# A change to a kernel

A Trainium2 kernel in Tile. Each change is traced through the code before it is run; then its result is given, and at the end why.

## The inputs

From the reference program:

~~~python
D_MODEL = 1024
BATCH = 1
SEQ = 1024
DEPTH = 1
DEC_BATCH = 8
DEC_SEQ = 16
PAST_LEN = 512
CHUNK = 64
MIX_WIDTH = D_MODEL
DN_WIDTH = MIX_WIDTH // 2
DN_HEADS = 4
DN_HEAD_DIM = DN_WIDTH // DN_HEADS
CONV_WIDTH = 4
CONV_CH = 3 * DN_WIDTH
POOL_WIDTH = MIX_WIDTH - DN_WIDTH
POOL_WINDOWS = (2, 4, 8, 16)
POOL_GROUPS = len(POOL_WINDOWS)
POOL_GROUP_DIM = POOL_WIDTH // POOL_GROUPS
POOL_HIST = max(POOL_WINDOWS) - 1
D_FF = 2816
N_IN = 4 * DN_WIDTH + 2 * DN_HEADS + POOL_WIDTH
EPS = 1e-6
kernel_name = "hybrid_deltanet_pool_macaron_step"
_drawn_inputs = setup_inputs
def setup_inputs(seed: int = 0) -> dict:
    key = jax.random.key(seed)
    ks = jax.random.split(key, 24)
    f32 = jnp.float32
    nrm = lambda k, shape, s: jax.random.normal(k, shape, f32) * s
    dt = jnp.exp(jax.random.uniform(ks[10], (DEPTH, DN_HEADS), f32, np.log(1e-3), np.log(1e-1)))
    return {
        "x_prompt": nrm(ks[0], (BATCH, SEQ, D_MODEL), 1.0),
        "x_sample": nrm(ks[1], (DEC_BATCH, DEC_SEQ, D_MODEL), 1.0),
        "state_delta": nrm(ks[2], (DEPTH, DEC_BATCH, DN_HEADS, DN_HEAD_DIM, DN_HEAD_DIM), 0.05),
        "state_conv": nrm(ks[3], (DEPTH, DEC_BATCH, CONV_WIDTH - 1, CONV_CH), 1.0),
        "state_pool": nrm(ks[4], (DEPTH, DEC_BATCH, POOL_HIST, POOL_WIDTH), 1.0),
        "norm_ffn1": 1.0 + nrm(ks[5], (DEPTH, D_MODEL), 0.02),
        "w_ffn1_gate": nrm(ks[6], (DEPTH, D_MODEL, D_FF), D_MODEL ** -0.5),
        "w_ffn1_up": nrm(ks[7], (DEPTH, D_MODEL, D_FF), D_MODEL ** -0.5),
        "w_ffn1_down": nrm(ks[8], (DEPTH, D_FF, D_MODEL), D_FF ** -0.5),
        "norm_mix": 1.0 + nrm(ks[9], (DEPTH, D_MODEL), 0.02),
        "w_in": nrm(ks[11], (DEPTH, D_MODEL, N_IN), D_MODEL ** -0.5),
        "conv_w": nrm(ks[12], (DEPTH, CONV_WIDTH, CONV_CH), CONV_WIDTH ** -0.5),
        "a_log": jnp.log(jax.random.uniform(ks[13], (DEPTH, DN_HEADS), f32, 1.0, 16.0)),
        "dt_bias": dt + jnp.log(-jnp.expm1(-dt)),
        "o_norm": 1.0 + nrm(ks[14], (DEPTH, DN_HEAD_DIM), 0.02),
        "w_pool": nrm(ks[15], (DEPTH, POOL_GROUPS, POOL_GROUP_DIM, POOL_GROUP_DIM), POOL_GROUP_DIM ** -0.5),
        "pool_scale": 1.0 + nrm(ks[16], (DEPTH, POOL_WIDTH), 0.02),
        "w_out": nrm(ks[17], (DEPTH, MIX_WIDTH, D_MODEL), MIX_WIDTH ** -0.5),
        "norm_ffn2": 1.0 + nrm(ks[18], (DEPTH, D_MODEL), 0.02),
        "w_ffn2_gate": nrm(ks[19], (DEPTH, D_MODEL, D_FF), D_MODEL ** -0.5),
        "w_ffn2_up": nrm(ks[20], (DEPTH, D_MODEL, D_FF), D_MODEL ** -0.5),
        "w_ffn2_down": nrm(ks[21], (DEPTH, D_FF, D_MODEL), D_FF ** -0.5),
        "norm_final": 1.0 + nrm(ks[22], (D_MODEL,), 0.02),
    }
def setup_inputs(seed=0):
    import zlib
    import numpy as np
    out = dict(_drawn_inputs(seed))
    spreads = {}
    factors = {'norm_ffn1': 4.562,
     'o_norm': 8.0,
     'pool_scale': 5.667,
     'norm_ffn2': 8.0,
     'norm_final': 2.812}
    for name, (base, spread) in spreads.items():
        noise = np.random.default_rng([zlib.crc32(name.encode()), seed]).standard_normal(out[name].shape)
        drawn = base * np.exp(spread * noise) if base else spread * noise
        out[name] = __import__('jax').numpy.asarray(drawn.astype(out[name].dtype))
    for name, factor in factors.items():
        out[name] = (out[name] * factor).astype(out[name].dtype)
    return out
~~~

## The kernel

This version passes the check below. Parts that the changes do not touch are left out, as marked.

~~~python
from contextlib import ExitStack
import concourse.bass as bass
import concourse.tile as tile
from concourse import mybir
from concourse._compat import with_exitstack
F32 = mybir.dt.float32
F32R = mybir.dt.float32r
AF = mybir.ActivationFunctionType
ALU = mybir.AluOpType
AX = mybir.AxisListType
P = 128
PRIO = 0
D = 1024
KT = D // P
DFF = 2816
NF = DFF // P
SEQ = 1024
NB, NS = 8, 16
TOK = SEQ + NB * NS
NH = 4
EPS = 1e-6
CHUNKS = [(0, 512), (512, 320), (832, 320)]
HIST = 15
WINS = (2, 4, 8, 16)
C_ID, C_TRI, C_STRIL, C_TRIS, C_STRILS, C_BLK, C_M16, C_M32, C_M64, C_NBLK, C_LOW, C_LOWS = [i * P for i in range(12)]
C_E16 = 12 * P
C_IND = C_E16 + 16
C_REC = C_IND + 8
C_END = C_REC + 64
@with_exitstack
def trunk(ctx: ExitStack, tc: tile.TileContext, xin, s0, convst, poolst, cm_in, vec_in, small_in,
# ... lines 32 to 34 left out
    V, A, G, T, SY = nc.vector, nc.scalar, nc.gpsimd, nc.tensor, nc.sync
    class Products:
        t = 0.0
        def put(self, r, time):
            self.t += time
        def matmul(self, out, lhs, rhs, **k):
            n = 1
            for d in out.shape[1:]:
                n *= d
            self.put(nc.tensor.matmul(out, lhs, rhs, **k),
                     n / 2400 + .003 if lhs.dtype == F32R else max(n, lhs.shape[-1]) / 600)
        def transpose(self, out, lhs, rhs):
            self.put(nc.tensor.transpose(out, lhs, rhs), out.shape[-1] / 1200)
    T = Products()
    const = ctx.enter_context(tc.tile_pool(name="const", bufs=1, side="left"))
    psum = ctx.enter_context(tc.tile_pool(name="psum", bufs=2, space=bass.MemoryType.PSUM))
    main = ctx.enter_context(tc.tile_pool(name="main", bufs=1, side="left"))
    uid = [0]
    def nm(s):
        uid[0] += 1
        return f"{s}_{uid[0]}"
    def pt(tag, shape=None):
        t = psum.tile([P, 512], F32, tag=tag, name=nm("ps_" + tag))
        return t
    vec = const.tile([P, 32 + 48 + 8 + 1], F32, tag="vec", name="vec")
    SY.dma_start(vec, vec_in)
    ident = const.tile([P, P], F32, tag="ident", name="ident")
    ones = const.tile([P, P], F32, tag="ones", name="ones")
    V.memset(ones, 1.0)
    epst = const.tile([P, 1], F32, tag="epst", name="epst")
# ... lines 65 to 67 left out
    SIZE = {f"A{i}": 2048 for i in range(7)} | {f"B{i}": 2560 for i in range(7)} | {f"R{i}": 1024 for i in range(4)}
    SIZE |= {"Q": 2048} | {f"O{i}": 1024 for i in range(7)}
    SIZE |= {f"x{c}{i}": KT // 2 * n for c, (_, n) in enumerate(CHUNKS) for i in range(2)}
    def region(tag, dt=F32):
        return main.tile([P, SIZE[tag]], dt, tag=tag, name=nm(tag))
    for tag in SIZE:
        region(tag)
    X = [None] * 3
    def x_new(c):
        X[c] = [region(f"x{c}{i}").rearrange("p (k n) -> p k n", k=KT // 2) for i in range(2)]
    def x_dma(c, dram, back=False):
        o, n = CHUNKS[c][0] * KT, KT // 2 * CHUNKS[c][1]
        for i in range(2):
            t, d = X[c][i].rearrange("p k n -> p (k n)"), dram[:, o + i * n:o + (i + 1) * n]
            SY.dma_start(d if back else t, t if back else d)
    def xk(c, k):
        return X[c][k // 4][:, k % 4, :]
    class Slots:
        def __init__(self):
            self.mem, self.n = {}, {}
        def place(self, t, *items):
            o = 0
            for tag, cols, bufs in items:
                for _ in range(bufs):
                    self.mem.setdefault(tag, []).append(t[:, o:o + cols])
                    o += cols
            assert o <= t.shape[-1], (o, items)
        def get(self, tag, *dims, slot=None):
            ring = self.mem[tag]
            if slot is None:
                slot = self.n.get(tag, 0)
                self.n[tag] = slot + 1
            size = 1
            for d in dims:
                size *= d
            t = ring[slot % len(ring)][:, :size]
            if len(dims) == 2:
                t = t.rearrange("p (a b) -> p a b", a=dims[0])
            if len(dims) == 3:
                t = t.rearrange("p (a b c) -> p a b c", a=dims[0], b=dims[1])
            return t
    W = {}
    pending = []
    def pace(ins):
        if pending:
            with tc.issue_after(ins):
                pending.pop(0)()
    def weights(raws, splits):
        W.update(raws=raws, splits=splits, i=0)
    def load_unit(src, e=None):
        i = W["i"]
        W["i"] += 1
        m = src.shape[-1]
        raw = region(W["raws"][i % len(W["raws"])])[:, :m]
        pace(SY.dma_start(raw, src).ins)
        hi, lo = [region(t, F32R)[:, :m] for t in W["splits"][i % len(W["splits"])]]
        A.copy(hi, raw)
        (e or V).tensor_sub(lo, raw, hi.bitcast(F32))
        return [t.rearrange("p (k c) -> p k c", c=P) for t in (hi, lo)]
    def load_mix(src, kind):
        with tc.high_priority(offset=300):
            return load_unit(src, G if kind in "o" else V)
    def mm3(out, whi, wlo, mhi, mlo, start, stop):
        T.matmul(out, whi, mhi, start=start, stop=False)
        T.matmul(out, whi, mlo, start=False, stop=False)
        T.matmul(out, wlo, mhi, start=False, stop=stop)
    def rstd_parts(c, tmp, r, fast=True):
        o, n = CHUNKS[c]
        acc = None
        for k in range(KT):
            s = tmp("nacc" if k == 0 else "nsq")[:, :n]
            A.activation(s, xk(c, k), AF.Square)
            if acc is None:
                acc = s
            else:
                V.tensor_add(acc, acc, s)
        if fast:
            yield
            yield from rstd_rest(n, acc, r)
        else:
            ss = pt("d")[:, :n]
            T.matmul(ss, ones, acc, start=True, stop=True)
            A.activation(r, ss, AF.Sqrt, bias=epst, scale=1.0 / D)
            V.reciprocal(r, r)
    def rstd_rest(n, acc, r):
        at = [min(i, n - P) for i in range(0, n, P)]
# ... lines 154 to 156 left out
        rt = const.tile([P, 4], F32, tag="rt", name=nm("rt"), bufs=3)[:, :len(at)]
# ... lines 158 to 163 left out
        A.copy(r, pr)
    def rstd_of(c, tmp, r, fast):
        for _ in rstd_parts(c, tmp, r, fast):
            pass
        return r
    def scale_split(c, wi, hi, lo):
        for k in range(KT):
            w = vec[:, wi * 8 + k:wi * 8 + k + 1]
            A.mul(hi[k], xk(c, k), w)
            V.scalar_tensor_tensor(lo[k], xk(c, k), w, hi[k].bitcast(F32), ALU.mult, ALU.subtract)
    def h_tiles(c):
        n = CHUNKS[c][1]
        t = [region(f"A{i}", F32R).rearrange("p (k n) -> p k n", n=n) for i in range(4)]
        return [[t[2 * j + k // 4][:, k % 4, :] for k in range(KT)] for j in range(2)]
    PAIRS = ((256, "A", (0, 0)), (320, "B", (1, 2)))
    STEPS = "B11 B21 T2 T1 T3 T4 B22".split()
    def halves(p):
        n, _, cs = PAIRS[p]
        return [[X[c][i][:, :, j * n:(j + 1) * n] if p == 0 else X[c][i] for i in range(2)] for j, c in enumerate(cs)]
    def operands(p, wi, RS):
        n, reg, cs = PAIRS[p]
        ns = Slots()
        op, turn = {}, [0]
        def split(name, src):
            t = region(f"{reg}{STEPS.index(name)}", F32R)[:, :8 * n].rearrange("p (s k n) -> p s k n", s=2, k=4)
            A.copy(t[:, 0], src)
            turn[0] += 1
            e = V if (name in ("B11", "T1") if RS else turn[0] % 2) else G
            e.tensor_sub(t[:, 1], src, t[:, 0].bitcast(F32))
            op[name] = [[t[:, s, k, :] for k in range(4)] for s in range(2)]
        def norm(c):
            m = CHUNKS[c][1]
            r = RS.get(c)
            if r is None:
                if not ns.mem:
                    ns.place(region(f"{reg}6"), ("nacc", 512, 1), ("nsq", 512, 2), ("r", 512, 1))
                r = ns.get("r", m)
                for _ in rstd_parts(c, lambda tag: ns.get(tag, 512), r):
                    yield op
            for k in range(KT):
                V.scalar_tensor_tensor(xk(c, k), xk(c, k), vec[:, wi * 8 + k:wi * 8 + k + 1], r, ALU.mult, ALU.mult)
                if k == 3:
                    yield op
            yield op
        (l1, l2), (r1, r2) = halves(p)
        for c in cs[:1 + p]:
            yield from norm(c)
        split("B11", l1)
        V.tensor_sub(l1, l1, r1)
        yield op
        split("T1", l1)
        yield op
        split("B21", l2)
        V.tensor_sub(r1, r2, r1)
        yield op
        split("B22", r2)
        yield op
        V.scalar_tensor_tensor(r2, l1, -1.0, r2, ALU.mult, ALU.subtract)
        split("T2", r2)
        yield op
        split("T3", r1)
        yield op
        V.scalar_tensor_tensor(l2, r2, -1.0, l2, ALU.mult, ALU.subtract)
        split("T4", l2)
        yield op
    def plain(f, units, cs, H, RS, fs, gk):
        g, u = units
        for c in cs:
            n = CHUNKS[c][1]
            pg, pu = pt("a")[:, :n], pt("b")[:, :n]
            for ps, (whi, wlo) in ((pg, g), (pu, u)):
                for k in range(KT):
                    mm3(ps, whi[:, k, :], wlo[:, k, :], H[c][0][k], H[c][1][k], k == 0, k == KT - 1)
            sg, su, go = fs.get("sg", n), fs.get("su", n), fs.get("go", 2, n)
            V.tensor_mul(sg, pg, RS[c])
            A.activation(sg, sg, AF.Silu)
            V.tensor_mul(su, pu, RS[c])
            V.tensor_mul(sg, sg, su)
            A.copy(go[:, 0], sg)
            G.tensor_sub(go[:, 1], sg, go[:, 0].bitcast(F32))
            SY.dma_start(gk[c][f].rearrange("p (s n) -> p s n", s=2), go.bitcast(F32))
    def gate_up(p, op, fs, wg, wu, gk, beside=lambda f: None):
        n, _, cs = PAIRS[p]
        gs = Slots()
        if p == 0:
            gs.place(region("x00"), ("p1", n, 2), ("c2", n, 2), ("c3", n, 2), ("sum", 512, 1))
            gs.place(region("x01", F32R), ("go", 4 * n, 2))
        else:
            gs.place(region("x10"), ("p1", n, 2), ("c2", n, 2))
            gs.place(region("x11"), ("c3", n, 2), ("sum", 512, 1))
            for i in range(2):
                gs.place(region(f"x2{i}", F32R), ("go", 4 * n, 1))
        for i in range(4):
            gs.place(region(f"R{i}"), ("raw", 1024, 1))
        gs.place(region("Q"), ("raw", 1024, 1), ("s", 512, 2))
        ring = [0]
        def piece(*src, more=None):
            t = region(f"O{ring[0] % 7}", F32R)
            ring[0] += 1
            hi, lo = t[:, :512], t[:, 512:]
            if len(src) == 2:
                t = gs.get("s", 512)
                G.tensor_add(t, *src)
                src = [t]
            src = src[0]
            if more:
                G.tensor_add(more[0], src, more[1])
            A.copy(hi, src)
            V.tensor_sub(lo, src, hi.bitcast(F32))
            return [x.rearrange("p (k c) -> p k c", k=4) for x in (hi, lo)]
        def product(ps, w, name, start=True, stop=True):
            (whi, wlo), (hhi, hlo) = w, op[name]
            for k in range(4):
                T.matmul(ps, whi[:, k, :], hhi[k], start=start and k == 0, stop=False, skip_group_check=True)
                T.matmul(ps, whi[:, k, :], hlo[k], start=False, stop=False, skip_group_check=True)
                T.matmul(ps, wlo[:, k, :], hhi[k], start=False, stop=stop and k == 3, skip_group_check=True)
        def load(f):
            raws = gs.get("raw", 1024), gs.get("raw", 1024)
            SY.dma_start(raws[0], wg[f])
            pace(SY.dma_start(raws[1], wu[f]).ins)
            return [r[:, i * 512:(i + 1) * 512] for r in raws for i in range(2)]
        def early(f):
            g1, g2, u1, u2 = w = load(f)
            be = pt("c")[:, :n]
            sm = gs.get("sum", 512)
            product(be, piece(u1, u2, more=(sm, g1)), "T1")
            c3 = gs.get("c3", n)
            A.mul(c3, be, -1.0)
            return w, c3, sm
        def keep(f, j, go, src):
            A.copy(go[:, 2 * j], src)
            G.tensor_sub(go[:, 2 * j + 1], src, go[:, 2 * j].bitcast(F32))
            d = gk[cs[j]][f].rearrange("p (s n) -> p s n", s=2)
            SY.dma_start(d[:, :, j * n:(j + 1) * n] if p == 0 else d, go[:, 2 * j:2 * j + 2].bitcast(F32))
        def tail(f, u2, al, p1, go):
            product(al, piece(u2), "T4", False, True)
            V.scalar_tensor_tensor(p1, al, -1.0, p1, ALU.mult, ALU.mult)
            keep(f, 0, go, p1)
        last = nxt = None
        for i, f in enumerate(fs):
            al, ga = pt("a")[:, :n], pt("b")[:, :n]
            p1, c2, go = gs.get("p1", n), gs.get("c2", n), gs.get("go", 4, n)
            if i == 0:
                nxt = early(f)
            (g1, g2, u1, u2), c3, sm = nxt
            product(al, piece(g1), "B11", True, True)
            A.copy(p1, al)
            product(ga, piece(g2), "B21")
            V.tensor_add(p1, p1, ga)
            A.activation(p1, p1, AF.Silu)
            if last:
                tail(*last)
            product(al, piece(sm), "T2", False, True)
            V.tensor_sub(c2, al, c3)
            de = pt("d")[:, :n]
            product(de, piece(sm, g2), "B22")
            V.tensor_add(c2, c2, de)
            A.activation(c2, c2, AF.Silu)
            if i + 1 < len(fs):
                nxt = early(fs[i + 1])
            product(al, piece(g1, u1), "T3", False, True)
            V.tensor_sub(c3, c3, al)
            G.tensor_mul(c2, c2, c3)
            keep(f, 1, go, c2)
            last = (f, u2, al, p1, go)
            beside(f)
        tail(*last)
    def down(c, wd, home, beside, done):
        n = CHUNKS[c][1]
        cuts = [(f0, min(8, NF - f0)) for f0 in range(0, NF, 8)]
        beside = iter(beside)
        groups = [(0, 1)] + [(d,) for d in range(2, KT)]
        for ds in groups:
            ps = {d: pt("d")[:, :n] for d in ds}
            for f0, m in cuts:
                for d in ds:
                    whi, wlo = load_unit(wd[d][:, f0 * P:(f0 + m) * P])
                    for i in range(m):
                        f = f0 + i
                        mm3(ps[d], whi[:, i, :], wlo[:, i, :], home[f][:, :n], home[f][:, n:], f == 0, f == NF - 1)
                    next(beside, None)
            for d in ds:
                V.scalar_tensor_tensor(xk(c, d), ps[d], 0.5, xk(c, d), ALU.mult, ALU.add)
                if done:
                    done(d)
        for _ in beside:
            pass
    SPLITS = (("O0", "O1"), ("O2", "O3"), ("O4", "O5"))
    def half_step(wi, wg, wu, gk, early):
        first = wi == 0
        src = xin if first else x_keep
        n, reg, cs = PAIRS[1]
        weights(("R0", "R1", "R2", "R3"), SPLITS)
        fs, ns = Slots(), Slots()
        rows = []
        for i in range(6):
            t = region(f"A{i}", F32R)
            rows += [t[:, j * n:(j + 1) * n] for j in range(6)]
        H = {c: [rows[16 * j + 8 * s:16 * j + 8 * s + 8] for s in range(2)] for j, c in enumerate(cs)}
        fs.place(region("x00"), ("sg", n, 2), ("su", n, 2))
        fs.place(region("x01", F32R), ("go", 2 * n, 2))
        ns.place(region("B6"), ("nacc", 512, 1), ("nsq", 512, 2))
        rq = region("Q")
        RS = {c: rq[:, j * 512:j * 512 + n] for j, c in enumerate(cs)}
        def norm(c):
            rstd_of(c, lambda tag: ns.get(tag, 512), RS[c], True)
        units = []
        for c, w in ((1, wg), (2, wu)):
            if first and c == 1:
                units.append(load_unit(w[0]))
            if first:
                x_new(c)
                x_dma(c, xin)
            scale_split(c, wi, *H[c])
            if not units or c == 2:
                units.append(load_unit(w[0]))
            if first and c == 1:
                SY.dma_start(ident, cm_in[:, :P])
            norm(c)
            if not first:
                x_dma(c, x_keep, True)
        for f in range(early):
            plain(f, units if f == 0 else (load_unit(wg[f]), load_unit(wu[f])), cs, H, RS, fs, gk)
        op = None
        for op in operands(1, wi, RS):
            pass
        nxt = [None, None]
        def beside(f):
            if f == early:
                x_new(0)
                x_dma(0, src)
            if f == early + 1:
                nxt[0] = operands(0, wi, {})
            if f > early:
                nxt[1] = next(nxt[0], nxt[1])
        gate_up(1, op, range(early, NF), wg, wu, gk, beside)
        for op in nxt[0]:
            nxt[1] = op
        fetch(1, gk, "B0", "B1", "B2", "B3", "B4", "B5")
        gate_up(0, nxt[1], range(NF), wg, wu, gk)
        rest()
    def downs(wd, gk, src, done=lambda c: None, after=lambda c: ()):
        weights(("R0", "R1", "O6"), SPLITS)
        x_new(1)
        fetch_x(1, src)
        fetch(0, gk, "B6", "x20", "x21", *[f"A{i}" for i in range(7)])
        x_new(0)
        fetch_x(0, src)
        down(1, wd, homes[1], (), done(1))
        rest()
        fetch(0, gk, "B0", "B1")
        rest()
        x_new(2)
        fetch(2, gk, "B2", "B3", "B4", "B5")
        fetch_x(2, src)
        down(0, wd, homes[0], after(1), done(0))
        rest()
        fetch(2, gk, "B6", "B0")
        rest()
        down(2, wd, homes[2], after(0), done(2))
        for _ in after(2):
            pass
        homes.clear()
    homes = {}
    def fetch(c, gk, *where):
        homes.setdefault(c, [])
        out = homes[c]
        n = 2 * CHUNKS[c][1]
        for tag in where:
            t = region(tag, F32R)
            for i in range(min(SIZE[tag] // n, NF - len(out))):
                f = len(out)
                out.append(t[:, i * n:(i + 1) * n])
                pending.append(lambda f=f: SY.dma_start(out[f].bitcast(F32), gk[c][f]))
    def fetch_x(c, dram):
        o, n = CHUNKS[c][0] * KT, KT // 2 * CHUNKS[c][1]
        for i in range(2):
            pending.append(lambda i=i: SY.dma_start(X[c][i].rearrange("p k n -> p (k n)"), dram[:, o + i * n:o + (i + 1) * n]))
    def rest():
        while pending:
            pending.pop(0)()
    half_step(0, wg1, wu1, g_keep, 4)
    downs(wd1, g_keep, xin)
    weights(("R0", "R1", "O6"), SPLITS)
    ms = Slots()
    mt = ms.get
    WIDE = HIST + 512 + NB * (HIST + NS)
    cm = region("Q")[:, :C_END]
    SY.dma_start(cm, cm_in)
    def cmat(c):
        return cm[:, c:c + P]
# ... lines 455 to 467 left out
    rb = mt("rstd", 640)
# ... lines 469 to 485 left out
    wab = const.tile([P, KT, 16], F32R, tag="wab", name="wab")
    A.copy(wab[:, :, 0:8], wabr)
    V.tensor_sub(wab[:, :, 8:16], wabr, wab[:, :, 0:8].bitcast(F32))
    S = [None] * NH
    free = [mt("S", P) for _ in range(5)]
    def ms_extra(t, n):
        return {tag: t[:, i * n:(i + 1) * n] for i, tag in enumerate(("k", "q", "gate"))}
    R = [mt("big", 512), rb[:, :320], rb[:, 320:]]
    ROWS = ((0, 1, 2, 0), (1, 0, 2, 1))
    def mix_block(blk, hb, extra, zrow):
# ... lines 496 to 498 left out
        H = [hb[c] for c in chunks]
        RS = R[0] if blk == 0 else rb
# ... lines 501 to 522 left out
            def col(i, w=4):
                return sc[:, i, :nu * 4].rearrange("p (u h) -> p u h", h=4)
            def bc(t):
                return t.unsqueeze(1).to_broadcast([P, nu, NH])
# ... lines 527 to 559 left out
        def project(w, evac):
            whi, wlo = w
            for i, ((o, n), (hi, lo)) in enumerate(zip(offs, H)):
                ps = pt("a")[:, :n]
                for k in range(KT):
                    mm3(ps, whi[:, k, :], wlo[:, k, :], hi[k], lo[k], k == 0, k == KT - 1)
                    if k % 4 == 4 - 1 and k < KT - 1:
                        yield 0
                with tc.high_priority(offset=PRIO):
                    evac(i, o, n, ps)
                yield 0
        def history(raw, hst, i, o, n, ps):
            m = min(o + n, 512) - o
            V.tensor_mul(raw[:, hst + o:hst + o + m], ps[:, :m], RS[:, o:o + m])
            if m < n:
                sv = raw[:, hst + 512:hst + 512 + NB * (hst + NS)].rearrange("p (b t) -> p b t", b=NB)
                V.tensor_mul(sv[:, :, hst:], ps[:, m:].rearrange("p (b t) -> p b t", b=NB),
                     RS[:, 512:640].rearrange("p (b t) -> p b t", b=NB))
# ... lines 578 to 602 left out
        def out_part(h, *parts):
            for j in range(2):
                w = load_mix(wout[2 * h + j], 'o')
                for (o, n), c in zip(offs, chunks):
                    for d in range(4):
                        po = pt("d")[:, :n]
                        for i, (hi, lo) in enumerate(parts):
                            mm3(po, w[0][:, 4 * i + d, :], w[1][:, 4 * i + d, :], hi[:, o:o + n], lo[:, o:o + n], i == 0, i == 1)
                        x = xk(c, 4 * j + d)
                        with tc.high_priority(offset=0):
                            V.tensor_add(x, x, po)
                        yield 0
        def oz_split(src, hi=None, lo=None, e=None):
            if hi is None:
                hi, lo = mt("ozh", 640), mt("ozl", 640)
            A.copy(hi[:, :nt], src)
            (e or V).tensor_sub(lo[:, :nt], src, hi[:, :nt].bitcast(F32))
            return hi, lo
        def p3(n):
            return pt("b")[:, :n * P].rearrange("p (u c) -> p u c", c=P)
        def get(tag, n, *dims):
            return mt(tag, 4, *dims)[:, :n] if n > 1 else mt(tag + "s", 1, *dims)
        def prework(h, q, k, v, samp):
# ... lines 626 to 644 left out
            DT = get("DT", n, P)
# ... lines 646 to 688 left out
        def inverse(pw):
# ... lines 690 to 704 left out
            def xrow(u, m):
                o = 16 * m if m < 8 else 128 + 8 * (m - 8) - 8
                return Xs[:, u, o + m + 1:o + 16]
# ... lines 708 to 717 left out
            U = pw["U"]
# ... lines 719 to 777 left out
            def finish():
                po = pt("c")[:, :P]
                T.transpose(po, osb, ident)
                gv = gate[:, pw["c0"] + u * P:pw["c0"] + (u + 1) * P]
                V.scalar_tensor_tensor(gv, gv, vec[:, 88:89], po, ALU.mult, ALU.mult)
# ... lines 783 to 866 left out
        def row_of(tag, h):
            row = 0 if tag == "v" else ROWS[blk][h]
            return extra[tag] if row == 2 else mt(tag, 640, slot=row)
        def proj(h):
            k = yield from conv_proj(1, h)
            q = yield from conv_proj(0, h)
            return k, q
        def gate_proj(h):
            gate = row_of("gate", h)
            wgt = load_mix(win[12 + h], 'g')
            yield from project(wgt, lambda i, o, n, ps: V.tensor_mul(gate[:, o:o + n], ps, RS[:, o:o + n]))
            A.activation(gate[:, :nt], gate[:, :nt], AF.Silu)
            return gate
# ... lines 880 to 915 left out
        def mapped(g, z, wpl):
            for o, n in offs:
                ps = pt("d")[:, :n]
                T.matmul(ps, wpl, z[:, o:o + n], start=True, stop=True)
                A.mul(z[:, o:o + n], ps, vec[:, 80 + g:81 + g])
# ... lines 921 to 969 left out
    def pair(acc, *sq):
        turn = [0]
        def get(tag):
            if tag == "nacc":
                return acc
            turn[0] += 1
            return sq[turn[0] % 2]
        return get
# ... lines 978 to 980 left out
    ahead = region("B4")
    z2 = ahead[:, 1536:]
    ahead = ms_extra(ahead, 512)
    blocks = {"A": mix_block(0, hb, ahead, lambda g: z2 if g % 2 == 0 else mt("z", WIDE))}
    def second():
        rows = []
        for tag in ("A0", "A1", "A2", "A3", "B4"):
            t = region(tag, F32R)
            rows += [t[:, i * 320:(i + 1) * 320] for i in range(SIZE[tag] // 320)]
        hb = {c: [rows[16 * (c - 1) + 8 * s:16 * (c - 1) + 8 * s + 8] for s in range(2)] for c in (1, 2)}
        for c in (1, 2):
            scale_split(c, 1, *hb[c])
        blocks["B"] = mix_block(1, hb, kept, lambda g: mt("z", WIDE))
        yield 1.5
    kept = {}
    def spill():
        x_dma(0, x_keep, True)
        kept.update(ms_extra(region("x00"), 640))
        xs = region("x01")
        ms.place(xs, ("S8", 1024, 1), ("kds", P, 2), ("vss", P, 2), ("ATs", P, 2), ("Us", P, 2))
        yield 0
    def task(name):
        b, w = name[0], name[1]
        if w == "H":
            return second()
        if w == "X":
            return spill()
        return blocks[b](w, int(name[2]))
    names = [b + w + str(h) for b in "AB" for w in "pvgmowycnx" for h in range(NH)] + ["Ad0", "Bd0", "Ar0", "BH0", "BX0"]
    names += ["B" + w + str(h) for w in "tzs" for h in range(NH)]
    after = {n: set() for n in names}
    def rule(n, *before):
        after[n].update(before)
    def prev(n, k=1):
        i = int(n[2]) - k
        return n[:2] + str(i) if i >= 0 else "A" + n[1] + str(i + NH) if n[0] == "B" and "A" + n[1] + "0" in after else None
# ... lines 1017 to 1053 left out
    assert not [n for n in fill if n not in names] and len(set(fill)) == len(fill)
    T.t = 0.0
    done, live = {}, {}
    cur = None
    left = list(urgent)
# ... lines 1059 to 1062 left out
        if cur is None and fill and all(i in done for i in after[fill[0]]):
# ... lines 1064 to 1093 left out
    half_step(2, wg2, wu2, g_keep, 4)
# ... lines 1095 to 1097 left out
    def square(c):
        def add(d):
            n = CHUNKS[c][1]
            t = nt.get("nsq" if d else "nacc", n)
            A.activation(t, xk(c, d), AF.Square)
            if d:
                V.tensor_add(squares[c], squares[c], t)
            else:
                squares[c] = t
        return add
# ... lines 1108 to 1141 left out
_OUTS = [("y", (P, KT * TOK)), ("pdelta", (NH, P, P)), ("pconv", (P, 36)), ("ppool", (P, 60)),
         ("sdelta", (NH, P, NB * P)), ("sconv", (P, 12 * NB * 3)), ("spool", (4, P, NB * HIST))]
def kernel(**inputs):
# ... lines 1145 to 1150 left out
    xin = np.concatenate([xT[:, :, o:o + n].transpose(1, 0, 2).reshape(P, KT * n) for o, n in CHUNKS], axis=1)
    def downs(w):
        return w.reshape(NF, P, KT, P).transpose(2, 1, 0, 3).reshape(KT, P, NF * P)
    def cols(w):
        return w.reshape(KT, P, -1, P).transpose(2, 1, 0, 3).reshape(-1, P, KT * P)
# ... lines 1156 to 1180 left out
    args = [nc.dram_tensor(k, v.shape, mybir.dt.from_np(v.dtype), kind="ExternalInput").ap() for k, v in arrays.items()]
    args += [nc.dram_tensor("out_" + k, s, F32, kind="ExternalOutput").ap() for k, s in _OUTS]
    args.append(nc.dram_tensor("x_keep", (P, KT * TOK), F32, kind="Internal").ap())
    args += [nc.dram_tensor(f"g_keep{c}", (NF, P, 2 * n), F32, kind="Internal").ap() for c, (_, n) in enumerate(CHUNKS)]
# ... lines 1185 to 1202 left out
~~~

## The check

Each version is built for the chip and then run in the instruction-level simulator with its race detector on. The run must end, and the outputs must be finite and agree with the reference within bounds. A version can fail by a data race, a semaphore race, a deadlock, NaN or inf, wrong values, a read of memory that it has not written, or a refusal by the build. The simulator fills memory that was never written with NaN and refuses most reads of bytes that still belong to an earlier tile. Tile gives a tile its slot at its first write; tiles of one tag take their slots in the order in which the code first writes them, while other ready work may be reordered; a deadlock over slots is found when the kernel is built. The race detector takes semaphore waits and drains, with what follows from them, as order. Queue order serves between TensorE's matmuls and transposes, except in the row-tile case below; on another engine it does not order a compute instruction's write after an earlier compute instruction's read, whatever the distance. It also counts as data races, when nothing orders them, two engines on one PSUM bank and 32-partition quadrant, reads included; two matmuls from different row tiles of one tiling mode into one bank and quadrant; and two Pool instructions in which different Q7 cores both read or both write the same 16 partitions, the cores being counted from each operand's start partition. A wait on an engine's compute instruction covers its earlier compute instructions. Most reads of SBUF or PSUM bytes last written under another tensor's name are refused, padding included.

## Change 1, to the kernel above

~~~diff
--- before.py
+++ after.py
@@ -114,19 +114,29 @@
                 pending.pop(0)()
     def weights(raws, splits):
         W.update(raws=raws, splits=splits, i=0)
-    def load_unit(src, e=None):
+    def load_unit(src, rows=None, e=None):
         i = W["i"]
         W["i"] += 1
-        m = src.shape[-1]
+        m = len(rows) * P if rows else src.shape[-1]
         raw = region(W["raws"][i % len(W["raws"])])[:, :m]
-        pace(SY.dma_start(raw, src).ins)
+        if rows:
+            o = 0
+            while o < len(rows):
+                n = 1
+                while o + n < len(rows) and rows[o + n] == rows[o] + n:
+                    n += 1
+                ins = SY.dma_start(raw[:, o * P:(o + n) * P], src[:, rows[o] * P:(rows[o] + n) * P]).ins
+                o += n
+        else:
+            ins = SY.dma_start(raw, src).ins
+        pace(ins)
         hi, lo = [region(t, F32R)[:, :m] for t in W["splits"][i % len(W["splits"])]]
         A.copy(hi, raw)
         (e or V).tensor_sub(lo, raw, hi.bitcast(F32))
         return [t.rearrange("p (k c) -> p k c", c=P) for t in (hi, lo)]
     def load_mix(src, kind):
         with tc.high_priority(offset=300):
-            return load_unit(src, G if kind in "o" else V)
+            return load_unit(src, None, G if kind in "o" else V)
     def mm3(out, whi, wlo, mhi, mlo, start, stop):
         T.matmul(out, whi, mhi, start=start, stop=False)
         T.matmul(out, whi, mlo, start=False, stop=False)
@@ -175,39 +185,28 @@
         n = CHUNKS[c][1]
         t = [region(f"A{i}", F32R).rearrange("p (k n) -> p k n", n=n) for i in range(4)]
         return [[t[2 * j + k // 4][:, k % 4, :] for k in range(KT)] for j in range(2)]
-    PAIRS = ((256, "A", (0, 0)), (320, "B", (1, 2)))
     STEPS = "B11 B21 T2 T1 T3 T4 B22".split()
-    def halves(p):
-        n, _, cs = PAIRS[p]
-        return [[X[c][i][:, :, j * n:(j + 1) * n] if p == 0 else X[c][i] for i in range(2)] for j, c in enumerate(cs)]
-    def operands(p, wi, RS):
-        n, reg, cs = PAIRS[p]
+    N = CHUNKS[1][1]
+    N0 = CHUNKS[0][1]
+    def operands(wi):
         ns = Slots()
+        ns.place(region("B6"), ("nacc", 512, 1), ("nsq", 512, 2), ("r", 512, 1))
         op, turn = {}, [0]
         def split(name, src):
-            t = region(f"{reg}{STEPS.index(name)}", F32R)[:, :8 * n].rearrange("p (s k n) -> p s k n", s=2, k=4)
+            t = region(f"B{STEPS.index(name)}", F32R)[:, :8 * N].rearrange("p (s k n) -> p s k n", s=2, k=4)
             A.copy(t[:, 0], src)
             turn[0] += 1
-            e = V if (name in ("B11", "T1") if RS else turn[0] % 2) else G
-            e.tensor_sub(t[:, 1], src, t[:, 0].bitcast(F32))
+            (V if turn[0] % 2 else G).tensor_sub(t[:, 1], src, t[:, 0].bitcast(F32))
             op[name] = [[t[:, s, k, :] for k in range(4)] for s in range(2)]
-        def norm(c):
-            m = CHUNKS[c][1]
-            r = RS.get(c)
-            if r is None:
-                if not ns.mem:
-                    ns.place(region(f"{reg}6"), ("nacc", 512, 1), ("nsq", 512, 2), ("r", 512, 1))
-                r = ns.get("r", m)
-                for _ in rstd_parts(c, lambda tag: ns.get(tag, 512), r):
-                    yield op
+        (l1, l2), (r1, r2) = X[1], X[2]
+        for c in (1, 2):
+            r = ns.get("r", N)
+            for _ in rstd_parts(c, lambda tag: ns.get(tag, 512), r):
+                yield op
             for k in range(KT):
                 V.scalar_tensor_tensor(xk(c, k), xk(c, k), vec[:, wi * 8 + k:wi * 8 + k + 1], r, ALU.mult, ALU.mult)
-                if k == 3:
+                if k % 4 == 3:
                     yield op
-            yield op
-        (l1, l2), (r1, r2) = halves(p)
-        for c in cs[:1 + p]:
-            yield from norm(c)
         split("B11", l1)
         V.tensor_sub(l1, l1, r1)
         yield op
@@ -226,37 +225,8 @@
         V.scalar_tensor_tensor(l2, r2, -1.0, l2, ALU.mult, ALU.subtract)
         split("T4", l2)
         yield op
-    def plain(f, units, cs, H, RS, fs, gk):
-        g, u = units
-        for c in cs:
-            n = CHUNKS[c][1]
-            pg, pu = pt("a")[:, :n], pt("b")[:, :n]
-            for ps, (whi, wlo) in ((pg, g), (pu, u)):
-                for k in range(KT):
-                    mm3(ps, whi[:, k, :], wlo[:, k, :], H[c][0][k], H[c][1][k], k == 0, k == KT - 1)
-            sg, su, go = fs.get("sg", n), fs.get("su", n), fs.get("go", 2, n)
-            V.tensor_mul(sg, pg, RS[c])
-            A.activation(sg, sg, AF.Silu)
-            V.tensor_mul(su, pu, RS[c])
-            V.tensor_mul(sg, sg, su)
-            A.copy(go[:, 0], sg)
-            G.tensor_sub(go[:, 1], sg, go[:, 0].bitcast(F32))
-            SY.dma_start(gk[c][f].rearrange("p (s n) -> p s n", s=2), go.bitcast(F32))
-    def gate_up(p, op, fs, wg, wu, gk, beside=lambda f: None):
-        n, _, cs = PAIRS[p]
-        gs = Slots()
-        if p == 0:
-            gs.place(region("x00"), ("p1", n, 2), ("c2", n, 2), ("c3", n, 2), ("sum", 512, 1))
-            gs.place(region("x01", F32R), ("go", 4 * n, 2))
-        else:
-            gs.place(region("x10"), ("p1", n, 2), ("c2", n, 2))
-            gs.place(region("x11"), ("c3", n, 2), ("sum", 512, 1))
-            for i in range(2):
-                gs.place(region(f"x2{i}", F32R), ("go", 4 * n, 1))
-        for i in range(4):
-            gs.place(region(f"R{i}"), ("raw", 1024, 1))
-        gs.place(region("Q"), ("raw", 1024, 1), ("s", 512, 2))
-        ring = [0]
+    def gate_up(wi, wg, wu, gk, H, RB, cs, ahead):
+        gs, ring = Slots(), [0]
         def piece(*src, more=None):
             t = region(f"O{ring[0] % 7}", F32R)
             ring[0] += 1
@@ -271,9 +241,9 @@
             A.copy(hi, src)
             V.tensor_sub(lo, src, hi.bitcast(F32))
             return [x.rearrange("p (k c) -> p k c", k=4) for x in (hi, lo)]
-        def product(ps, w, name, start=True, stop=True):
-            (whi, wlo), (hhi, hlo) = w, op[name]
+        def product(ps, w, hs, start=True, stop=True):
             for k in range(4):
+                (whi, wlo), (hhi, hlo) = w, hs
                 T.matmul(ps, whi[:, k, :], hhi[k], start=start and k == 0, stop=False, skip_group_check=True)
                 T.matmul(ps, whi[:, k, :], hlo[k], start=False, stop=False, skip_group_check=True)
                 T.matmul(ps, wlo[:, k, :], hhi[k], start=False, stop=stop and k == 3, skip_group_check=True)
@@ -282,65 +252,126 @@
             SY.dma_start(raws[0], wg[f])
             pace(SY.dma_start(raws[1], wu[f]).ins)
             return [r[:, i * 512:(i + 1) * 512] for r in raws for i in range(2)]
-        def early(f):
-            g1, g2, u1, u2 = w = load(f)
-            be = pt("c")[:, :n]
-            sm = gs.get("sum", 512)
-            product(be, piece(u1, u2, more=(sm, g1)), "T1")
-            c3 = gs.get("c3", n)
+        def keep(f, c, go, src):
+            A.copy(go[:, 0], src)
+            G.tensor_sub(go[:, 1], src, go[:, 0].bitcast(F32))
+            SY.dma_start(gk[c][f].rearrange("p (s n) -> p s n", s=2), go.bitcast(F32))
+        H0 = [[H[s][4 * i:4 * i + 4] for s in range(2)] for i in range(2)]
+        def gated0(f, pg, pu):
+            sg, su, go = cs.get("sg", N0), cs.get("su", N0), cs.get("go", 2, N0)
+            V.tensor_mul(sg, pg, RB)
+            A.activation(sg, sg, AF.Silu)
+            yield
+            V.tensor_mul(su, pu, RB)
+            V.tensor_mul(sg, sg, su)
+            keep(f, 0, go, sg)
+            yield
+        def temps():
+            gs.place(region("x10"), ("p1", N, 2), ("c2", N, 2))
+            gs.place(region("x11"), ("c3", N, 2), ("sum", 512, 1))
+            for i in range(2):
+                gs.place(region(f"x2{i}", F32R), ("go1", 2 * N, 1), ("go2", 2 * N, 1))
+        def fifth(w):
+            be, sm, c3 = pt("c")[:, :N], gs.get("sum", 512), gs.get("c3", N)
+            product(be, piece(w[2], w[3], more=(sm, w[0])), op["T1"])
             A.mul(c3, be, -1.0)
-            return w, c3, sm
-        def keep(f, j, go, src):
-            A.copy(go[:, 2 * j], src)
-            G.tensor_sub(go[:, 2 * j + 1], src, go[:, 2 * j].bitcast(F32))
-            d = gk[cs[j]][f].rearrange("p (s n) -> p s n", s=2)
-            SY.dma_start(d[:, :, j * n:(j + 1) * n] if p == 0 else d, go[:, 2 * j:2 * j + 2].bitcast(F32))
-        def tail(f, u2, al, p1, go):
-            product(al, piece(u2), "T4", False, True)
-            V.scalar_tensor_tensor(p1, al, -1.0, p1, ALU.mult, ALU.mult)
-            keep(f, 0, go, p1)
-        last = nxt = None
-        for i, f in enumerate(fs):
-            al, ga = pt("a")[:, :n], pt("b")[:, :n]
-            p1, c2, go = gs.get("p1", n), gs.get("c2", n), gs.get("go", 4, n)
-            if i == 0:
-                nxt = early(f)
-            (g1, g2, u1, u2), c3, sm = nxt
-            product(al, piece(g1), "B11", True, True)
+            return c3, sm
+        def left_gate(al, g1, g2):
+            p1, ga = gs.get("p1", N), pt("b")[:, :N]
+            w1 = piece(g1)
+            product(al, w1, op["B11"])
             A.copy(p1, al)
-            product(ga, piece(g2), "B21")
+            w2 = piece(g2)
+            product(ga, w2, op["B21"])
             V.tensor_add(p1, p1, ga)
             A.activation(p1, p1, AF.Silu)
-            if last:
-                tail(*last)
-            product(al, piece(sm), "T2", False, True)
+            return p1, w1, w2
+        def right_gate(al, sm, g2, c3):
+            c2, de = gs.get("c2", N), pt("d")[:, :N]
+            product(al, piece(sm), op["T2"], False)
             V.tensor_sub(c2, al, c3)
-            de = pt("d")[:, :n]
-            product(de, piece(sm, g2), "B22")
+            product(de, piece(sm, g2), op["B22"])
             V.tensor_add(c2, c2, de)
             A.activation(c2, c2, AF.Silu)
-            if i + 1 < len(fs):
-                nxt = early(fs[i + 1])
-            product(al, piece(g1, u1), "T3", False, True)
+            return c2
+        def right_up(f, al, g1, u1, c2, c3):
+            product(al, piece(g1, u1), op["T3"], False)
             V.tensor_sub(c3, c3, al)
-            G.tensor_mul(c2, c2, c3)
-            keep(f, 1, go, c2)
-            last = (f, u2, al, p1, go)
-            beside(f)
-        tail(*last)
+            V.tensor_mul(c2, c2, c3)
+            keep(f, 2, gs.get("go2", 2, N), c2)
+        def left_up(f, al, w4, p1):
+            product(al, w4, op["T4"], False)
+            V.scalar_tensor_tensor(p1, al, -1.0, p1, ALU.mult, ALU.mult)
+            keep(f, 1, gs.get("go1", 2, N), p1)
+        gs.place(region("Q"), ("raw", 1024, 1), ("s", 512, 2))
+        for i in range(4):
+            gs.place(region(f"R{i}"), ("raw", 1024, 1))
+        build = operands(wi)
+        op = None
+        for f in range(ahead):
+            g1, g2, u1, u2 = load(f)
+            pg, pu = pt("b")[:, :N0], pt("a")[:, :N0]
+            done = gated0(f, pg, pu)
+            product(pg, piece(g1), H0[0], True, False)
+            product(pg, piece(g2), H0[1], False, True)
+            next(done)
+            product(pu, piece(u1), H0[0], True, False)
+            product(pu, piece(u2), H0[1], False, True)
+            next(done)
+            for _ in range(3):
+                op = next(build, op)
+        for op in build:
+            pass
+        temps()
+        for f in range(ahead, NF):
+            g1, g2, u1, u2 = w = load(f)
+            c3, sm = fifth(w)
+            al = pt("a")[:, :N]
+            p1, w1, w2 = left_gate(al, g1, g2)
+            pg, pu = pt("b")[:, :N0], pt("c")[:, :N0]
+            done = gated0(f, pg, pu)
+            product(pg, w1, H0[0], True, False)
+            product(pg, w2, H0[1], False, True)
+            next(done)
+            c2 = right_gate(al, sm, g2, c3)
+            product(pu, piece(u1), H0[0], True, False)
+            right_up(f, al, g1, u1, c2, c3)
+            w4 = piece(u2)
+            product(pu, w4, H0[1], False, True)
+            next(done)
+            left_up(f, al, w4, p1)
+        yield
+        last = None
+        nxt = None
+        for f in range(ahead):
+            if not nxt:
+                w = load(f)
+                nxt = w, fifth(w)
+            (g1, g2, u1, u2), (c3, sm) = nxt
+            al = pt("a")[:, :N]
+            p1, _, _ = left_gate(al, g1, g2)
+            if last:
+                left_up(last[0], last[1], piece(last[2]), last[3])
+            c2 = right_gate(al, sm, g2, c3)
+            if f + 1 < ahead:
+                w = load(f + 1)
+                nxt = w, fifth(w)
+            right_up(f, al, g1, u1, c2, c3)
+            last = f, al, u2, p1
+        left_up(last[0], last[1], piece(last[2]), last[3])
     def down(c, wd, home, beside, done):
         n = CHUNKS[c][1]
-        cuts = [(f0, min(8, NF - f0)) for f0 in range(0, NF, 8)]
+        fs = list(home)
+        cuts = [(i, fs[i:i + 8]) for i in range(0, NF, 8)]
         beside = iter(beside)
         groups = [(0, 1)] + [(d,) for d in range(2, KT)]
         for ds in groups:
             ps = {d: pt("d")[:, :n] for d in ds}
-            for f0, m in cuts:
+            for at, cut in cuts:
                 for d in ds:
-                    whi, wlo = load_unit(wd[d][:, f0 * P:(f0 + m) * P])
-                    for i in range(m):
-                        f = f0 + i
-                        mm3(ps[d], whi[:, i, :], wlo[:, i, :], home[f][:, :n], home[f][:, n:], f == 0, f == NF - 1)
+                    whi, wlo = load_unit(wd[d], cut)
+                    for i, f in enumerate(cut):
+                        mm3(ps[d], whi[:, i, :], wlo[:, i, :], home[f][:, :n], home[f][:, n:], at + i == 0, at + i == NF - 1)
                     next(beside, None)
             for d in ds:
                 V.scalar_tensor_tensor(xk(c, d), ps[d], 0.5, xk(c, d), ALU.mult, ALU.add)
@@ -349,92 +380,72 @@
         for _ in beside:
             pass
     SPLITS = (("O0", "O1"), ("O2", "O3"), ("O4", "O5"))
-    def half_step(wi, wg, wu, gk, early):
+    AHEAD = 6
+    def half_step(wi, wg, wu, gk):
         first = wi == 0
         src = xin if first else x_keep
-        n, reg, cs = PAIRS[1]
-        weights(("R0", "R1", "R2", "R3"), SPLITS)
-        fs, ns = Slots(), Slots()
-        rows = []
-        for i in range(6):
-            t = region(f"A{i}", F32R)
-            rows += [t[:, j * n:(j + 1) * n] for j in range(6)]
-        H = {c: [rows[16 * j + 8 * s:16 * j + 8 * s + 8] for s in range(2)] for j, c in enumerate(cs)}
-        fs.place(region("x00"), ("sg", n, 2), ("su", n, 2))
-        fs.place(region("x01", F32R), ("go", 2 * n, 2))
-        ns.place(region("B6"), ("nacc", 512, 1), ("nsq", 512, 2))
-        rq = region("Q")
-        RS = {c: rq[:, j * 512:j * 512 + n] for j, c in enumerate(cs)}
-        def norm(c):
-            rstd_of(c, lambda tag: ns.get(tag, 512), RS[c], True)
-        units = []
-        for c, w in ((1, wg), (2, wu)):
-            if first and c == 1:
-                units.append(load_unit(w[0]))
-            if first:
+        x_new(0)
+        for i in range(2):
+            for j in range(2):
+                o = i * 4 * N0 + j * 2 * N0
+                SY.dma_start(X[0][i][:, 2 * j:2 * j + 2, :].rearrange("p k n -> p (k n)"), src[:, o:o + 2 * N0])
+        if first:
+            for c in (1, 2):
                 x_new(c)
-                x_dma(c, xin)
-            scale_split(c, wi, *H[c])
-            if not units or c == 2:
-                units.append(load_unit(w[0]))
-            if first and c == 1:
-                SY.dma_start(ident, cm_in[:, :P])
-            norm(c)
-            if not first:
+                pending.append(lambda c=c: x_dma(c, xin))
+            pending.append(lambda: SY.dma_start(ident, cm_in[:, :P]))
+        else:
+            for c in (1, 2):
                 x_dma(c, x_keep, True)
-        for f in range(early):
-            plain(f, units if f == 0 else (load_unit(wg[f]), load_unit(wu[f])), cs, H, RS, fs, gk)
-        op = None
-        for op in operands(1, wi, RS):
+        H = h_tiles(0)
+        cs = Slots()
+        cs.place(region("A4"), ("sg", N0, 2), ("su", N0, 1), ("rb", N0, 1))
+        cs.place(region("A5", F32R), ("go", 2 * N0, 2))
+        ns = Slots()
+        ns.place(region("A6"), ("nacc", 512, 1), ("nsq", 512, 2))
+        RB = cs.get("rb", N0)
+        scale_split(0, wi, *H)
+        rstd_of(0, lambda tag: ns.get(tag, 512), RB, True)
+        run = gate_up(wi, wg, wu, gk, H, RB, cs, AHEAD)
+        next(run)
+        homes.clear()
+        rows = list(range(AHEAD, NF)) + list(range(AHEAD))
+        fetch(1, gk, rows[:21], *[f"A{i}" for i in range(7)])
+        for _ in run:
             pass
-        nxt = [None, None]
-        def beside(f):
-            if f == early:
-                x_new(0)
-                x_dma(0, src)
-            if f == early + 1:
-                nxt[0] = operands(0, wi, {})
-            if f > early:
-                nxt[1] = next(nxt[0], nxt[1])
-        gate_up(1, op, range(early, NF), wg, wu, gk, beside)
-        for op in nxt[0]:
-            nxt[1] = op
-        fetch(1, gk, "B0", "B1", "B2", "B3", "B4", "B5")
-        gate_up(0, nxt[1], range(NF), wg, wu, gk)
         rest()
+        fetch(1, gk, rows[21:], "B0")
     def downs(wd, gk, src, done=lambda c: None, after=lambda c: ()):
         weights(("R0", "R1", "O6"), SPLITS)
         x_new(1)
         fetch_x(1, src)
-        fetch(0, gk, "B6", "x20", "x21", *[f"A{i}" for i in range(7)])
-        x_new(0)
-        fetch_x(0, src)
+        rows = list(range(NF))
+        fetch(0, gk, rows[:12], *[f"B{i}" for i in range(1, 7)])
         down(1, wd, homes[1], (), done(1))
         rest()
-        fetch(0, gk, "B0", "B1")
-        rest()
-        x_new(2)
-        fetch(2, gk, "B2", "B3", "B4", "B5")
-        fetch_x(2, src)
+        fetch(0, gk, rows[12:], "A0", "A1", "A2", "A3", "A4")
+        fetch(2, gk, rows[:8], "x20", "x21", "B0")
         down(0, wd, homes[0], after(1), done(0))
         rest()
-        fetch(2, gk, "B6", "B0")
+        fetch(2, gk, rows[8:], "B1", "B2", "B3", "B4")
+        x_new(2)
+        fetch_x(2, src)
         rest()
         down(2, wd, homes[2], after(0), done(2))
         for _ in after(2):
             pass
-        homes.clear()
     homes = {}
-    def fetch(c, gk, *where):
-        homes.setdefault(c, [])
-        out = homes[c]
+    def fetch(c, gk, rows, *where):
+        out = homes.setdefault(c, {})
         n = 2 * CHUNKS[c][1]
+        left = list(rows)
         for tag in where:
             t = region(tag, F32R)
-            for i in range(min(SIZE[tag] // n, NF - len(out))):
-                f = len(out)
-                out.append(t[:, i * n:(i + 1) * n])
+            for i in range(min(SIZE[tag] // n, len(left))):
+                f = left.pop(0)
+                out[f] = t[:, i * n:(i + 1) * n]
                 pending.append(lambda f=f: SY.dma_start(out[f].bitcast(F32), gk[c][f]))
+        assert not left
     def fetch_x(c, dram):
         o, n = CHUNKS[c][0] * KT, KT // 2 * CHUNKS[c][1]
         for i in range(2):
@@ -442,7 +453,7 @@
     def rest():
         while pending:
             pending.pop(0)()
-    half_step(0, wg1, wu1, g_keep, 4)
+    half_step(0, wg1, wu1, g_keep)
     downs(wd1, g_keep, xin)
     weights(("R0", "R1", "O6"), SPLITS)
     ms = Slots()
@@ -1091,7 +1102,7 @@
     SY.dma_start(pconv, cout.rearrange("p t j -> p (t j)"))
     SY.dma_start(sconv, scout.rearrange("p t b j -> p (t b j)"))
     SY.dma_start(ppool, ucar.rearrange("p g t -> p (g t)"))
-    half_step(2, wg2, wu2, g_keep, 4)
+    half_step(2, wg2, wu2, g_keep)
     nt = Slots()
     nt.place(region("Q"), ("nacc", 512, 1), ("nsq", 512, 1), ("r", 512, 2))
     squares = {}
~~~

### Trace

1. The hunks in order.
   - `load_unit(src, rows=None, e=None)`: gathers runs of P columns into one raw tile, then calls `pace` once. `load_mix` passes `None` for rows.
   - `operands(wi)`: serves chunks 1 and 2 only. Its temporaries sit in B6 and its operands in B0..B6.
   - `plain` is gone. `gate_up` becomes a generator that adds chunk 0 on `H` (A0..A3), with temporaries in A4 and A5 and PSUM tags a to d.
   - `down`: walks `list(home)` in cuts of 8.
   - `half_step`: loads X[0] directly. On the first call the x loads of chunks 1 and 2 and the `ident` load go into `pending`.
   - `downs`: new homes, `x_new(0)` removed, one `rest()` removed.
   - `fetch`: takes rows, fills a dict and asserts that no row is left.

2. `load_unit` operands. Other callers reach it through `load_mix`, which passes the engine third. For chunk 1, `fs` is 6..21 then 0..5, so the cuts are 6..13, 14..21 and 0..5. Each is one run, with widths 1024, 1024 and 768. R0 and R1 hold 1024 columns and O6 holds 1024. Each run writes all `m` columns before `A.copy(hi, raw)` reads them, and that closes it.

3. Placements. A4 holds 2·512 + 512 + 512 = 2048 and A5 holds 2·1024 = 2048, both exact. A6 holds 1536 of 2048. x10 has 4·320 = 1280 columns, and p1 and c2 take 4·320 = 1280. x11 takes 640 + 512 = 1152. Each x2i takes two items of 640. All fit.

4. `O` ring in the main loop. For one f the pieces are: T1 weights, w1, w2, sm, sm+g2, u1, g1+u1, u2. Does w1 outlive its tile? `product(pg, w1, ...)` comes after one further piece, w2, so only one of the seven tags has moved on. w4 feeds `pu` and then `left_up` with no piece between them. Closed.

5. PSUM. Each of the tags a, b, c and d has two banks. In one trip the order is c (be), a (al), b (ga), b (pg), c (pu), d (de). Each is evacuated in the same trip: `A.mul(c3, be, -1.0)`, `V.tensor_add(p1, p1, ga)`, and `gated0` for pg and pu. `al` starts in B11 and is then accumulated into by T2, T3 and T4. Its only start flag is in B11, and no other group opens in that bank while it lives. The Trainium skill's PSUM page says a start clears bits only in its own bank and quadrants, so the other groups leave it whole.

6. X inputs of `operands` in the first half step. `pending` holds x(1), x(2) and ident. `load(0)` pops x(1). The three `next(build, op)` calls of trip 0 read only X[1]. `load(1)` pops x(2). The build's first read of X[2] follows the c=1 yields: rstd, k=3, k=7, then rstd of c=2 in trip 1. That is after `load(1)`, so it closes.

7. `ident` in the first half step. Who writes it before `rstd_of(0, ..., RB, True)`? The old code issued `SY.dma_start(ident, cm_in[:, :P])` before its first `norm`. The new one queues it third in `pending`, so it goes out at `load(2)`, after the norm of chunk 0. Most of `rstd_rest` is left out, so whether it reads `ident` cannot be shown. It takes per-token values in a [P,4] tile to rows of `pr`, which makes the read likely. The question stays open as a strong suspicion.

8. Homes of chunk 1. Seven A tiles of 2048 hold 3·7 = 21 rows of 640, and `rows[21:]` is one row (f=5) for B0. The second part of `gate_up` has 6 loads, popping rows 6..11, and `rest()` issues the others after the `keep` of f = 0..5. Row 5 is left pending. In `downs` it is the first pop of `down(1)`, and it is read only in cut 3, after at least 5 loads. X[1] is read after 6 loads, by which time the two x pops (second and third) are out. Closed.

9. First homes of chunk 0. `rows[:12]` goes to B1..B6, two rows of 1024 in each. `down(1)` makes 24 loads, and `rest()` follows. All twelve are issued. X[0] remains in x00 and x01: nothing in the new half step writes it, since `scale_split` only reads it.

10. Remaining homes of chunk 0. After that `rest()` the code reads
   `fetch(0, gk, rows[12:], "A0", "A1", "A2", "A3", "A4")`
   `fetch(2, gk, rows[:8], "x20", "x21", "B0")`
   `down(0, wd, homes[0], after(1), done(0))`.
   Capacity agrees: 5·2 = 10 rows, and 2 + 2 + 4 = 8 rows, so the assert holds. But `fetch` only appends lambdas, and the old `rest()` between `fetch(0, ...)` and `down(0, ...)` is gone. So 18 loads are pending, rows 12..21 first, when `down(0)` starts. In the first `downs`, `after(1)` is `()`, so `beside` pops nothing.

11. The pops by hand, with group (0, 1) and one pop per `load_unit`:
   - load 1 (d=0, rows 0..7) pops row 12.
   - load 2 (d=1, rows 0..7) pops row 13.
   - load 3 (d=0, rows 8..15) pops row 14. Then `mm3(ps[d], ..., home[f][:, :n], home[f][:, n:], ...)` runs for f = 8..15.
   
   home[15] is the second half of the new A1 tile. Its DMA is issued only by load 4.
   - load 5 (d=0, rows 16..21) pops row 16, while rows 17..21 are read. A3 and A4 have had no write at all at that point.

12. Could dependency tracking save this? The read is recorded before the write in code order, so the later DMA is ordered after the read and not before it. The bytes of A1 columns 1024..2047 were last written as chunk 1's gate rows, under the earlier A1 tile. Under the new name nobody has written them. The first matmul on home[15] therefore reads another tile's leftovers, on every schedule.

13. Last homes. `fetch(2, gk, rows[8:], ...)` has 14 rows in 16 places and is followed by `rest()` before `down(2)`. X[2] is loaded there too. Closed.

14. Weighing. Step 11 is a certain early read, fixed by the order in which the code emits the DMA lambdas and the matmuls. Step 7 would be met earlier and is the same kind of fault. Tiles read before any write (A3, A4, perhaps `ident`) might instead trip the build, which lowers certainty about the label only. The forecast is a read of memory not yet written under its name.

Verdict before the run: it reads memory that it has not written, or goes out of bounds (chance of passing: 3 in 100).

### Result

The version deadlocked.

~~~text
DeadlockException: Deadlock detected!
Tile x01_1017_9370 (needed by I-9805, InstDMACopy from kernel.py::840) is waiting for a slot of tag 'x01' of pool 'main' (bufs=1); all of that tag's slots are held by x01_34_105.
Tile Q_1402_12430 (needed by I-12435, InstDMACopy from kernel.py::252) is waiting for a slot of tag 'Q' of pool 'main' (bufs=1); all of that tag's slots are held by Q_668_6708.
Tile x20_586_6002 (needed by I-6018, InstDMACopy from kernel.py::452) is waiting for a slot of tag 'x20' of pool 'main' (bufs=1); all of that tag's slots are held by x20_499_5289.
Tile x21_587_6003 (needed by I-6019, InstDMACopy from kernel.py::452) is waiting for a slot of tag 'x21' of pool 'main' (bufs=1); all of that tag's slots are held by x21_500_5290.
Tile B1_676_6717 (needed by I-6726, InstMemset from kernel.py::493) is waiting for a slot of tag 'B1' of pool 'main' (bufs=1); all of that tag's slots are held by B1_582_5998.
Tile B4_685_6771 (needed by I-6807, InstActivation from kernel.py::149) is waiting for a slot of tag 'B4' of pool 'main' (bufs=1); all of that tag's slots are held by B4_585_6001.
Tile A0_951_8789 (needed by I-8794, InstActivation from kernel.py::182) is waiting for a slot of tag 'A0' of pool 'main' (bufs=1); all of that tag's slots are held by A0_680_6732.
Tile A1_952_8790 (needed by I-8806, InstActivation from kernel.py::182) is waiting for a slot of tag 'A1' of pool 'main' (bufs=1); all of that tag's slots are held by A1_681_6733.
Tile R0_629_6365 (needed by I-6366, InstDMACopy from kernel.py::128) is waiting for a slot of tag 'R0' of pool 'main' (bufs=1); all of that tag's slots are held by R0_619_6279.
Tile ps_d_608_6192 (needed by I-6199, InstMatmult from kernel.py::44) is waiting for a slot of tag 'd' of pool 'psum' (bufs=2); all of that tag's slots are held by ps_d_588_6020, ps_d_589_6021.
[cut]
~~~

## Trying a fix

The message's x20 and x21 lines name the circle. `x_new(2)` makes x20_586 and x21_587, whose loads I-6018 and I-6019 wait for x20_499 and x21_500. Those hold rows 0..3 of chunk 2, placed by the changed line `fetch(2, gk, rows[:8], "x20", "x21", "B0")`, and every group of `down(2)` reads them. ps_d_588 and ps_d_589, its first group, are freed only by the add into `xk(2, d)`, which needs X[2]; ps_d_608, the d=2 group, waits for them. The list is cut. Homes outside X[2] are needed: A5 and A6 are free after `down(1)`, and with B0 hold ten rows. Steps 10 and 11 also hold, so chunk 0's rows need their `rest()` back. By step 7, `ident` is likely read before its queued load, so it is loaded directly.

~~~diff
--- before.py
+++ after.py
@@ -394,5 +394,5 @@
                 x_new(c)
                 pending.append(lambda c=c: x_dma(c, xin))
-            pending.append(lambda: SY.dma_start(ident, cm_in[:, :P]))
+            SY.dma_start(ident, cm_in[:, :P])
         else:
             for c in (1, 2):
@@ -425,5 +425,6 @@
         rest()
         fetch(0, gk, rows[12:], "A0", "A1", "A2", "A3", "A4")
-        fetch(2, gk, rows[:8], "x20", "x21", "B0")
+        rest()
+        fetch(2, gk, rows[:8], "A5", "A6", "B0")
         down(0, wd, homes[0], after(1), done(0))
         rest()
~~~

X[2] now takes slots whose last users finished in the half step, so `down(2)` can drain its PSUM tiles. Eight rows fit as 3 + 3 + 2, and the other fourteen fit the sixteen places of B1..B4. All chunk 0 rows are written before `down(0)` reads them, and `ident` before the first norm. The remaining risk is a hidden fault in the new `gate_up`, or a left-out use of A5 or A6 beside the last down pass. Chance of passing: 77 in 100.

The patched version passed the check.

The pass confirms that the three lines together suffice; no run tested one alone, and the patched version was not run on a chip. The patch cures the circle by moving the rows. It gives up x20 and x21 as gate-row homes, the pacing of chunk 0's last ten row loads among the weight loads of `down(0)`, and the queued `ident` load. The `ident` hunk rests on left-out lines of `rstd_rest`, as the try's "likely" says.

## Why change 1 failed

The deciding rule is that a slot of a bufs=1 tag is held until its tile's last access, so a later tile of the tag must not be needed before that access can run. It comes from the message and the code. Before the change chunk 2's rows were kept in B tiles only, and x20 and x21 held rows of chunk 0, all read in `down(0)`, which needs nothing of X[2].

On a chip. The build stops while the instructions are being ordered, so no program exists and nothing reaches a chip.

The trace in hindsight. Step 13 went wrong: "X[2] is loaded there too. Closed." It counted 14 rows in 16 places and never asked who still held x20 and x21. Step 10 had itself counted those two tags as homes of chunk 2. Setting `fetch(2, gk, rows[:8], "x20", "x21", "B0")` beside `x_new(2)` before `down(2, wd, homes[2], ...)` shows the clash.

Steps 10 and 11 hold, and with step 12 they describe, by the code, a second fault. Step 12 errs in one detail: chunk 1's three gate rows of 640 end at column 1919 of A1, so columns 1920..2047 were last written under the still older A1 tile of `H`. They too were last written under another tile's name. The build stops at the deadlock, before the simulator could refuse such a read, so it was wrong to forecast this fault as the label. The patched version lacks it, since a `rest()` now follows `fetch(0, gk, rows[12:], ...)`.

Step 7's suspicion about `ident` was not tested alone. The patched version loads it before `rstd_of`, but the deciding lines of `rstd_rest` are left out.

To carry over. When a change moves stored operands into a bufs=1 tag, list every later tile of that tag and check that the old tile's last access does not depend on the new tile, directly or through other waits, such as, here, PSUM slots that only an evacuation into the new tile frees.
